# A change to a kernel

A Trainium2 kernel in raw Bass. Each change is traced through the code before it is run; then its result is given, and at the end why.

## The inputs

From the reference program:

~~~python
D_MODEL = 1024
BATCH = 1
SEQ = 256
DEPTH = 2
HEAD_DIM = 64
SWEEP_BLOCK = 128
RMS_EPS = 1e-6
NEG_INF = -1e30
MLA_HEADS = 8
MLA_Q_RANK = 256
MLA_KV_RANK = 128
MLA_NOPE = 64
MLA_ROPE = 32
MLA_V = 64
ROPE_THETA = 10000.0
SWA_HEADS = 8
SWA_KV_HEADS = 2
SWA_WINDOW = 128
MOBA_HEADS = 8
MOBA_BLOCK = 256
MOBA_TOPK = 3
SB_HEADS = 8
REL_BUCKETS = 32
REL_MAX_DIST = 2048
REL_HEADS = 8
N_GROUPS = 4
EXPERTS_PER_GROUP = 8
N_EXPERTS = N_GROUPS * EXPERTS_PER_GROUP
EXPERT_TOPK = 2
D_EXPERT = 256
MOE_CHUNK = 128
N_EVEN = (DEPTH + 1) // 2
N_ODD = DEPTH // 2
SWA_Q_W = SWA_HEADS * HEAD_DIM
SWA_KV_W = SWA_KV_HEADS * HEAD_DIM
IN_EVEN = MLA_Q_RANK + MLA_KV_RANK + MLA_ROPE + SWA_Q_W + 2 * SWA_KV_W
SPLIT_EVEN = (MLA_Q_RANK, MLA_Q_RANK + MLA_KV_RANK, MLA_Q_RANK + MLA_KV_RANK + MLA_ROPE,
              MLA_Q_RANK + MLA_KV_RANK + MLA_ROPE + SWA_Q_W,
              MLA_Q_RANK + MLA_KV_RANK + MLA_ROPE + SWA_Q_W + SWA_KV_W)
_drawn_inputs = setup_inputs
def setup_inputs(seed: int = 0) -> dict:
    key = jax.random.key(seed)
    k = jax.random.split(key, 21)
    f32 = jnp.float32
    nrm = lambda kk, shape, fan_in: jax.random.normal(kk, shape, f32) * fan_in ** -0.5
    gain = lambda kk, shape: 1.0 + 0.05 * jax.random.normal(kk, shape, f32)
    return {
        "x": jax.random.normal(k[0], (BATCH, SEQ, D_MODEL), f32),
        "norm_mix": gain(k[1], (DEPTH, D_MODEL)),
        "norm_ffn": gain(k[2], (DEPTH, D_MODEL)),
        "norm_final": gain(k[3], (D_MODEL,)),
        "rel_bias_table": 0.3 * jax.random.normal(k[4], (REL_BUCKETS, REL_HEADS), f32),
        "w_in_even": nrm(k[5], (N_EVEN, D_MODEL, IN_EVEN), D_MODEL),
        "g_mla_q": gain(k[6], (N_EVEN, MLA_Q_RANK)),
        "g_mla_kv": gain(k[7], (N_EVEN, MLA_KV_RANK)),
        "w_mla_qb": nrm(k[8], (N_EVEN, MLA_Q_RANK, MLA_HEADS * (MLA_NOPE + MLA_ROPE)), MLA_Q_RANK),
        "w_mla_kvb": nrm(k[9], (N_EVEN, MLA_KV_RANK, MLA_HEADS * (MLA_NOPE + MLA_V)), MLA_KV_RANK),
        "swa_sinks": 0.5 * jax.random.normal(k[10], (N_EVEN, SWA_HEADS), f32),
        "w_out_even": nrm(k[11], (N_EVEN, MIX_EVEN, D_MODEL), MIX_EVEN),
        "w_in_odd": nrm(k[12], (N_ODD, D_MODEL, IN_ODD), D_MODEL),
        "w_out_odd": nrm(k[13], (N_ODD, MIX_ODD, D_MODEL), MIX_ODD),
        "moe_w_group": nrm(k[14], (DEPTH, D_MODEL, N_GROUPS), D_MODEL),
        "moe_b_group": 0.01 * jax.random.normal(k[15], (DEPTH, N_GROUPS), f32),
        "moe_w_router": nrm(k[16], (DEPTH, D_MODEL, N_EXPERTS), D_MODEL),
        "moe_b_router": 0.01 * jax.random.normal(k[17], (DEPTH, N_EXPERTS), f32),
        "moe_w_gate": nrm(k[18], (DEPTH, N_EXPERTS, D_MODEL, D_EXPERT), D_MODEL),
        "moe_w_up": nrm(k[19], (DEPTH, N_EXPERTS, D_MODEL, D_EXPERT), D_MODEL),
        "moe_w_down": nrm(k[20], (DEPTH, N_EXPERTS, D_EXPERT, D_MODEL), D_EXPERT),
    }
def setup_inputs(seed=0):
    import zlib
    import numpy as np
    out = dict(_drawn_inputs(seed))
    spreads = {}
    factors = {'moe_b_group': 8.0, 'moe_b_router': 2.816}
    for name, (base, spread) in spreads.items():
        noise = np.random.default_rng([zlib.crc32(name.encode()), seed]).standard_normal(out[name].shape)
        drawn = base * np.exp(spread * noise) if base else spread * noise
        out[name] = __import__('jax').numpy.asarray(drawn.astype(out[name].dtype))
    for name, factor in factors.items():
        out[name] = (out[name] * factor).astype(out[name].dtype)
    return out
~~~

## The kernel

This version passes the check below. Parts that the changes do not touch are left out, as marked.

~~~python
from contextlib import ExitStack
import numpy as np
import concourse.bass as bass
from concourse import mybir
F32 = mybir.dt.float32
I32 = mybir.dt.int32
ALU = mybir.AluOpType
ACT = mybir.ActivationFunctionType
AX = mybir.AxisListType
P = 128
T = 256
TT = T // P
D = 1024
KD = D // P
HALF = D // 2
HEADS = 8
HD = 64
DEPTH = 2
EPS = 1e-6
NEG = -1e30
MLA_QR, MLA_KVR, ROPE = 256, 128, 32
MLA_SCALE = float(HD + ROPE) ** -0.5
HEAD_SCALE = float(HD) ** -0.5
WINDOW = 128
BUCKETS, MAX_DIST = 32, 2048
GROUPS, PER_GROUP = 4, 8
EXPERTS = GROUPS * PER_GROUP
FE = 256
SLOTS = 32
LOT = P // SLOTS
LOTS = EXPERTS // LOT
ROUNDS = T // SLOTS
BUILDS = LOTS + 1
RING = 6
SLOT_COLS = KD * HALF
BLK = T + P
def shape_constants():
    p = np.arange(P)[:, None]
    q = np.arange(P)
    t = np.arange(T)
    parts = {}
    parts["ident"] = (p == q[None]).astype(np.float32)
    parts["earlier"] = (p < q[None]).astype(np.float32)
    parts["ones"] = np.ones((P, P), np.float32)
    parts["stack"] = (p % SLOTS == np.arange(SLOTS)[None]).astype(np.float32)
    parts["iota"] = np.broadcast_to(q.astype(np.float32), (P, P))
    parts["first4"] = np.broadcast_to(np.arange(GROUPS, 0, -1, dtype=np.float32), (P, GROUPS))
    parts["first32"] = np.broadcast_to(np.arange(EXPERTS, 0, -1, dtype=np.float32), (P, EXPERTS))
    parts["slot0"] = np.broadcast_to(SLOTS * np.arange(EXPERTS, dtype=np.float32), (P, EXPERTS))
    parts["limits"] = np.broadcast_to(SLOTS * np.arange(1, ROUNDS, dtype=np.float32), (P, ROUNDS - 1))
    freqs = (np.float32(10000.0) ** (-np.arange(0, ROPE, 2, dtype=np.float32) / np.float32(ROPE))).astype(np.float32)
    ang = np.arange(T, dtype=np.float32)[None, :] * freqs[:, None]
    cos, sin = np.cos(ang).astype(np.float32), np.sin(ang).astype(np.float32)
    one = np.ones((HD, T), np.float32)
    parts["qrope"] = np.concatenate([one, cos, cos, sin, -sin])
    parts["kcos"] = np.concatenate([one, cos, cos, cos, cos])
    parts["ksin"] = np.concatenate([one, -sin, sin, sin, -sin])
    k2, k1 = t[None, :], q[None, :]
    parts["causal"] = np.concatenate([np.where(k2 <= p + P, 0.0, NEG), np.where(k1 <= p, 0.0, NEG)], 1)
    parts["strict"] = np.concatenate([np.where(k2 < p + P, 0.0, NEG), np.where(k1 < p, 0.0, NEG)], 1)
    carry = np.ones((P, BLK))
    carry[:, [T - 1, BLK - 1]] = 0.0
    parts["carry"] = carry
    at, n = {}, 0
    for name, a in parts.items():
        at[name] = (n, n + a.shape[1])
        n += a.shape[1]
    return np.ascontiguousarray(np.concatenate([np.asarray(a, np.float32) for a in parts.values()], 1)), at
def distance_constants():
    dist = T - 1 - np.arange(BLK)
# ... lines 71 to 81 left out
PAR = {}
# ... lines 83 to 87 left out
PAR_COLS = _n
class Banks:
    def __init__(self, nc, ctx):
        self.t = [ctx.enter_context(nc.psum_tensor(f"bank{i}", [P, 512], F32)) for i in range(8)]
        self.full = [ctx.enter_context(nc.semaphore(f"bank{i}_full")) for i in range(8)]
        self.free = [ctx.enter_context(nc.semaphore(f"bank{i}_free")) for i in range(8)]
        self.uses = [0] * 8
        self.at = {}
    def plan(self, key, bank):
        self.at[key] = (bank, self.uses[bank])
        self.uses[bank] += 1
    def begin(self, pe, key):
        b, n = self.at[key]
        if n:
            pe.wait_ge(self.free[b], n)
        return self.t[b]
    def written(self, ins, key):
        ins.then_inc(self.full[self.at[key][0]], 1)
    def read(self, eng, key):
        b, n = self.at[key]
        eng.wait_ge(self.full[b], n + 1)
        return self.t[b]
    def taken(self, eng, key):
        b, n = self.at[key]
        eng.wait_ge(self.free[b], n + 1)
    def release(self, ins, key):
        ins.then_inc(self.free[self.at[key][0]], 1)
class Steps:
    def __init__(self, sem):
        self.sem, self.n = sem, 0
    def __call__(self, eng, ins):
        self.n += 1
        ins.then_inc(self.sem, 1)
        eng.wait_ge(self.sem, self.n)
def trunk(nc, x, stream, kvb, router_w, params, table, consts, onehot, masks, w_gate, w_up, w_down, out, at):
    ctx = ExitStack()
    with ctx:
        def sb(name, shape, dt=F32):
            return ctx.enter_context(nc.sbuf_tensor(name, shape, dt))
        sems = {}
        def sem(name):
            if name not in sems:
                sems[name] = ctx.enter_context(nc.semaphore(name))
            return sems[name]
        B = Banks(nc, ctx)
        bank = B.t
        bias_rows = nc.dram_tensor("bias_rows", [2, HEADS, P * (BLK + 1)], F32, kind="Internal").ap()
# ... lines 135 to 137 left out
        rw = sb("rw", [P, DEPTH, KD, GROUPS + EXPERTS])
# ... lines 139 to 144 left out
        uT = sb("uT", [P, KD, T])
# ... lines 146 to 158 left out
        st = sb("st", [P, 16])
        lg = sb("lg", [P, TT, GROUPS + EXPERTS])
        mem = sb("mem", [P, TT, EXPERTS])
# ... lines 162 to 168 left out
        def view(tile, a, shape):
            flat = tile[:, :, :].rearrange("p a b -> p (a b)")[:, a:a + int(np.prod(shape))]
            names = " ".join("abc"[:len(shape)])
            sizes = dict(zip("abc"[1:], shape[1:]))
            return flat.rearrange(f"p ({names}) -> p {names}", **sizes) if len(shape) > 1 else flat
# ... lines 174 to 180 left out
        wT = view(v2, 3 * TT * P, [T])
        xg = view(bias, 0, [KD, P])
        part = view(bias, D, [2, 512])
        ys = view(bias, 2 * D, [2, HALF])
        def c(name, rows_=slice(0, P)):
            return con[rows_, at[name][0]:at[name][1]]
        def pcol(name, k=None):
            a, b = PAR[name]
            return par[:, a:b] if k is None else par[:, a + k:a + k + 1]
        ident, ones = c("ident"), c("ones")
        def win(s):
            return ring[:, s, :].rearrange("p (k n) -> p k n", k=KD)
        B.plan("rows", 7)
        upto = []
        for l in range(DEPTH):
            for b in range(4):
                B.plan(("uT", l, "mix", b), b)
            if l == 0:
                for i, b in enumerate((4, 5, 6, 7)):
                    B.plan(("low", i), b)
                for i in range(2):
                    B.plan(("swq", i), i)
                B.plan("swk", 2)
                B.plan("ssq", 4)
                B.plan("swv", 3)
                for i in range(4):
                    B.plan(("mq", i), (0, 1, 5, 6)[i])
                for i in range(4):
                    B.plan(("mk", i), (7, 2, 3, 4)[i])
                for i in range(TT):
                    B.plan(("mv", i), i)
            else:
                for i in range(12):
                    B.plan(("in1", i), (4 + i) % 8)
            for n in range(2 * HEADS):
                B.plan(("s", l, n), n % 3)
                B.plan(("t", l, n), 3 + n % 2)
                if n % 2 == 0:
                    B.plan(("o", l, n // 2), 5 + (n // 2) % 3)
            for i in range(4):
                B.plan(("out", l, i), i)
            for b in range(4):
                B.plan(("uT", l, "ffn", b), 4 + b)
            for tt in range(TT):
                B.plan(("route", l, tt), tt)
            B.plan(("rank", l), 2)
            upto.append(list(B.uses))
        moe1 = [2 + LOTS] * 4 + [3 + LOTS] * 2
        moe0 = [1] * RING
        land = {("in", 0): [0] * RING, ("moe", 0): [16] * RING,
                ("in", 1): [16 + 32 * LOTS] * RING, ("out", 1): [32 + 32 * LOTS] * RING,
                ("moe", 1): [32 + 32 * LOTS] * 4 + [48 + 32 * LOTS] * 2}
        def arrived(eng, phase, s):
            eng.wait_ge(sem(f"slot{s}_landed"), land[phase][s] + 16)
        class Set:
            def __init__(self, name, l, ring_base, land_base, own):
                self.name, self.l, self.free_base, self.land_base = name, l, ring_base, land_base
                self.sel_built = sem(f"{name}_sel_built")
                self.wsel_built = sem(f"{name}_wsel_built")
                self.sel_step = sem(f"{name}_sel_step")
                self.gathered = sem(f"{name}_gathered")
                self.x_ready = sem(f"{name}_x_ready")
                self.w_turned = sem(f"{name}_w_turned")
                self.w_ready = sem(f"{name}_w_ready")
                self.part_ready = sem(f"{name}_part_ready")
                self.summed = sem(f"{name}_summed")
                self.silu_ready = sem(f"{name}_silu_ready")
                self.h_ready = sem(f"{name}_h_ready")
                self.y_done = sem(f"{name}_y_done")
# ... lines 250 to 253 left out
                self.landed = [sem(f"{'more' + str(l) + '_' if own else ''}slot{s}_landed") for s in range(RING)]
                self.freed = [sem(f"{'more' + str(l) + '_' if own else ''}slot{s}_freed") for s in range(RING)]
        main = [Set("moe", l, [n - LOTS * l for n in (moe0, moe1)[l]],
                    [n - 32 * LOTS * l for n in land[("moe", l)]], False) for l in range(DEPTH)]
        more = [Set(f"more{l}", l, [1] * RING, [0] * RING, True) for l in range(DEPTH)]
        PLACING = 3
        AWAY = -65536.0
        def h_complete(eng, i):
            if i == 0:
                eng.wait_ge(sem("x_loaded"), 16 * TT)
            elif i % 2:
                for b in range(4):
                    B.taken(eng, ("out", i // 2, b))
            else:
                eng.wait_ge(sem(f"moe_added{i // 2 - 1}"), 1)
        def pv_done(eng, l, n):
            if n % 2 == 0:
                eng.wait_ge(sem(f"pv_even{l}"), n // 2 + 1)
            else:
                B.read(eng, ("o", l, n // 2))
        def swa_head(n):
            return (n - HEADS) // 2 + 4 * (n % 2)
        def in1_reads(eng, e, which):
            dst = ([qT[:, 2 * i:2 * i + 2, :] for i in (0, 1)] + [kT[:, 2 * i:2 * i + 2, :] for i in (0, 1)]
                   + [v1[:, i, :] for i in range(TT)]
                   + [qT[:, 4 + 2 * i:6 + 2 * i, :] for i in (0, 1)] + [kT[:, 4 + 2 * i:6 + 2 * i, :] for i in (0, 1)]
                   + [v2[:, i, :] for i in range(TT)])
            for i in range(12):
                if i % 2 == which:
                    src = B.read(eng, ("in1", i))
                    o = dst[i]
                    s = src[:, :] if i in (4, 5, 10, 11) else src[:, :].rearrange("p (c t) -> p c t", c=2)
                    if which:
                        ins = e.activation(o, s, ACT.Copy)
                    else:
                        ins = e.tensor_copy(o, s)
                    B.release(ins, ("in1", i))
        def act_lot(act, q, it):
            for e in range(LOT):
                act.wait_ge(q.freed[e], q.free_base[e] + 1 + it)
                if e >= 2:
                    act.wait_ge(q.summed, it * LOT + (e - 1))
                nc.scalar.activation(part[:, e % 2, :], bank[e % 2][:, :], ACT.Copy).then_inc(q.part_ready, 1)
            act.wait_ge(q.summed, it * LOT + LOT)
            nc.scalar.activation(sil[:, :, :], bank[2][:, 0:2 * P].rearrange("p (j s) -> p j s", j=2),
                                 ACT.Silu).then_inc(q.silu_ready, 1)
            act.wait_ge(q.y_done, it + 1)
            nc.scalar.activation(ys[:, 0, :], bank[4][:, :], ACT.Copy).then_inc(q.y0_ready, 1)
        def route(dve, V, l, step):
            NG = GROUPS
            def wide(a, n):
                return a.unsqueeze(2).broadcast_to([P, TT, n])
            for tt in range(TT):
                src = B.read(dve, ("route", l, tt))
                ins = V.tensor_tensor(lg[:, tt, :], src[:, 0:NG + EXPERTS], pcol(f"rbias{l}"), ALU.add)
                B.release(ins, ("route", l, tt))
            B.taken(dve, ("route", l, TT - 1))
            G, E = lg[:, :, 0:NG], lg[:, :, NG:]
            best = rt[:, 0, :, 0:8]
            def col(i):
                return best[:, :, i]
            step(dve, V.tensor_reduce(col(0), G, AX.X, ALU.max))
            V.tensor_tensor(rt[:, 1, :, 0:NG], G, wide(col(0), NG), ALU.subtract).then_inc(sem(f"glog_ready{l}"), 1)
            def first_max(x_, top, order, n_, tmp, mark):
                for tt in range(TT):
                    ins = V.scalar_tensor_tensor(out=tmp[:, tt, :], in0=x_[:, tt, :], scalar=best[:, tt, top:top + 1],
                                                 in1=order, op0=ALU.is_equal, op1=ALU.mult)
                step(dve, ins)
                step(dve, V.tensor_reduce(col(1), tmp, AX.X, ALU.max))
                step(dve, V.tensor_tensor(mark, tmp, wide(col(1), n_), ALU.is_equal))
            first_max(G, 0, c("first4"), NG, rt[:, 2, :, 0:NG], rt[:, 3, :, 0:NG])
            step(dve, V.tensor_scalar(rt[:, 2, :, 0:NG], rt[:, 3, :, 0:NG], 1.0, -NEG, ALU.subtract, ALU.mult))
            step(dve, V.tensor_tensor(rt[:, 4, :, :].rearrange("p t (g e) -> p t g e", g=NG),
                                      E.rearrange("p t (g e) -> p t g e", g=NG),
                                      rt[:, 2, :, 0:NG].unsqueeze(3).broadcast_to([P, TT, NG, PER_GROUP]), ALU.add))
            step(dve, V.tensor_reduce(col(2), rt[:, 4, :, :], AX.X, ALU.max))
            first_max(rt[:, 4, :, :], 2, c("first32"), EXPERTS, rt[:, 5, :, :], rt[:, 6, :, :])
            step(dve, V.scalar_tensor_tensor(out=rt[:, 4, :, :], in0=rt[:, 6, :, :], scalar=3.0 * NEG,
                                             in1=rt[:, 4, :, :], op0=ALU.mult, op1=ALU.add))
            step(dve, V.tensor_reduce(col(3), rt[:, 4, :, :], AX.X, ALU.max))
            first_max(rt[:, 4, :, :], 3, c("first32"), EXPERTS, rt[:, 5, :, :], rt[:, 7, :, :])
            V.tensor_tensor(mem[:, :, :], rt[:, 6, :, :], rt[:, 7, :, :], ALU.add).then_inc(sem("members"), 1)
            V.tensor_tensor(st[:, 10:12], col(3), col(2), ALU.subtract).then_inc(sem(f"gap_ready{l}"), 1)
            def marked(dst, i, values):
                for tt in range(TT):
                    ins = V.tensor_tensor_reduce(rt[:, 8 + i, tt, :], rt[:, 6 + i, tt, :], values(tt), 1.0, 0.0,
                                                 ALU.mult, ALU.add, dst[:, tt, i:i + 1])
                return ins
            for i in range(2):
                ins = marked(base, i, lambda tt: c("slot0"))
            step(dve, ins)
            dve.wait_ge(sem(f"gexp_ready{l}"), 1)
            step(dve, V.tensor_reduce(col(4), rt[:, 1, :, 0:NG], AX.X, ALU.add))
            dve.wait_ge(sem(f"gapexp_ready{l}"), 1)
            step(dve, V.scalar_tensor_tensor(out=col(5), in0=st[:, 12:14], scalar=1.0, in1=col(4),
                                             op0=ALU.add, op1=ALU.mult))
            step(dve, V.reciprocal(gate[:, :, 0], col(5)))
            step(dve, V.tensor_tensor(gate[:, :, 1], gate[:, :, 0], st[:, 12:14], ALU.mult))
            src = B.read(dve, ("rank", l))
            for i in range(2):
                marked(rank, i, lambda tt: src[:, tt * EXPERTS:(tt + 1) * EXPERTS])
            ins = V.tensor_reduce(st[:, 14:15], src[:, TT * EXPERTS:(TT + 1) * EXPERTS], AX.X, ALU.max)
            B.release(ins, ("rank", l))
            B.taken(dve, ("rank", l))
        def count_rounds(dve, V, l, step):
            step(dve, V.tensor_scalar(rt[:, 10, 0, 0:ROUNDS - 1], c("limits"), st[:, 14:15], None, ALU.is_lt))
            step(dve, V.tensor_reduce(st[:, 15:16], rt[:, 10, 0, 0:ROUNDS - 1], AX.X, ALU.add))
            V.tensor_scalar(nrounds[:, :], st[:, 15:16], 1.0, None, ALU.add).then_inc(sem(f"rounds_known{l}"), 1)
        def placing(V, later):
            over, pos, under = rt[:, 11, :, 0:2], rt[:, 12, :, 0:2], rt[:, 13, :, 0:2]
            V.tensor_scalar(over, rank[:, :, :], float(SLOTS), AWAY, ALU.is_ge, ALU.mult)
            ins = V.tensor_tensor(pos, base[:, :, :], rank[:, :, :], ALU.add)
            if later:
                yield V.tensor_scalar(under, rank[:, :, :], 0.0, AWAY, ALU.is_lt, ALU.mult)
                yield V.tensor_tensor(over, over, under, ALU.add)
            else:
                yield ins
            yield V.tensor_tensor(cur[:, :, :], pos, over, ALU.add)
        def place(dve, V, step):
            for ins in placing(V, False):
                step(dve, ins)
        def next_round(dve, V, l, r):
            s = sem(f"round_step{l}")
            n = (r - 1) * (PLACING + 1)
            V.tensor_scalar(rank[:, :, :], rank[:, :, :], float(SLOTS), None, ALU.subtract).then_inc(s, 1)
            dve.wait_ge(s, n + 1)
            for k, ins in enumerate(placing(V, True)):
                ins.then_inc(s, 1)
                dve.wait_ge(s, n + k + 2)
        def pick(dve, V, q, n):
            for tt in range(TT):
                ins = V.tensor_scalar(sel[:, tt, :], c("iota"), cur[:, tt, 0:1], None, ALU.is_equal)
            ins.then_inc(q.sel_step, 1)
            dve.wait_ge(q.sel_step, n * 2 + 1)
            for tt in range(TT):
                ins = V.scalar_tensor_tensor(out=sel[:, tt, :], in0=c("iota"), scalar=cur[:, tt, 1:2],
                                             in1=sel[:, tt, :], op0=ALU.is_equal, op1=ALU.add)
            ins.then_inc(q.sel_built, 1)
            for tt in range(TT):
                for i in range(2):
                    ins = V.tensor_scalar(wsel[:, 2 * tt + i, :], c("iota"), cur[:, tt, i:i + 1],
                                          gate[:, tt, i:i + 1], ALU.is_equal, ALU.mult)
            ins.then_inc(q.wsel_built, 1)
            dve.wait_ge(q.wsel_built, n + 1)
            V.tensor_scalar(cur[:, :, :], cur[:, :, :], float(P), None, ALU.subtract).then_inc(q.sel_step, 1)
            dve.wait_ge(q.sel_step, n * 2 + 2)
        def dve_lot(dve, V, q, it, n):
            l = q.l
            gain = par[:, PAR[f"gffn{l}"][0]:PAR[f"gffn{l}"][1]]
            for hf in range(2):
                dve.wait_ge(q.gathered, it * 2 + (hf + 1))
                ks = slice(4 * hf, 4 * hf + 4)
                V.tensor_tensor(xg[:, ks, :], bank[(3, 2)[hf]][:, :].rearrange("p (k s) -> p k s", k=4),
                                gain[:, ks].unsqueeze(2).broadcast_to([P, 4, P]), ALU.mult).then_inc(q.x_ready, 1)
            dve.wait_ge(q.w_turned, it + 1)
            V.tensor_copy(wT[:, :], bank[4][:, 0:T]).then_inc(q.w_ready, 1)
            pick(dve, V, q, n)
            dve.wait_ge(q.silu_ready, it + 1)
            V.tensor_tensor(hT[:, :, :], sil[:, :, :], bank[2][:, 2 * P:4 * P].rearrange("p (j s) -> p j s", j=2),
                            ALU.mult).then_inc(q.h_ready, 1)
            dve.wait_ge(q.freed[RING - 1], q.free_base[RING - 1] + 1 + it)
            V.tensor_copy(ys[:, 1, :], bank[5][:, :]).then_inc(q.y1_ready, 1)
            for hf in range(2):
                for tt in range(TT):
                    dve.wait_ge(q.combined, it * 4 + (2 * hf + tt + 1))
                    dst = h[:, tt, hf * HALF:(hf + 1) * HALF]
                    V.tensor_tensor(dst, dst, bank[6 + tt][:, :], ALU.add).then_inc(q.added, 1)
        def pe_lot(pe, q, it, n):
            def mm(o, lhsT, rhs, start, stop, **kw):
                return nc.tensor.matmul(o, lhsT, rhs, start=start, stop=stop, **kw)
            pe.wait_ge(q.sel_built, n + 1)
            for hf in range(2):
                for k in range(4):
                    for tt in range(TT):
                        src = u[:, tt, :].rearrange("p (d k) -> p k d", k=KD)[:, 4 * hf + k, :]
                        ins = mm(bank[(3, 2)[hf]][:, k * P:(k + 1) * P], src, sel[:, tt, :], tt == 0, tt == TT - 1)
                ins.then_inc(q.gathered, 1)
            pe.wait_ge(q.wsel_built, n + 1)
            for tt in range(TT):
                for i in range(2):
                    ins = mm(bank[4][:, tt * P:(tt + 1) * P], wsel[:, 2 * tt + i, :], ident, i == 0, i == 1)
            ins.then_inc(q.w_turned, 1)
            def total(e):
                pe.wait_ge(q.part_ready, it * LOT + (e + 1))
                for j in range(4):
                    ins = mm(bank[2][:, j * P + e * SLOTS:j * P + (e + 1) * SLOTS],
                             part[:, e % 2, j * P:(j + 1) * P], c("stack"), True, True)
                ins.then_inc(q.summed, 1)
            for e in range(LOT):
# ... lines 443 to 481 left out
            def up_loads(q, it, g):
                for e in range(LOT):
                    sp.wait_ge(q.freed[e], q.free_base[e] + it)
                    half = ring[:, e, :].rearrange("p (w n) -> p w n", w=2)
                    for w, src in enumerate((w_gate, w_up)):
                        one = src[q.l, bass.ds(g * LOT + e, 1)].rearrange("e (p k) f -> p (e k f)", k=KD)
                        sp.dma_start(half[:, w, :], one).then_inc(q.landed[e], 16)
            def down_loads(q, it, g):
                for pair in range(LOT // 2):
                    s = LOT + pair
                    sp.wait_ge(q.freed[s], q.free_base[s] + it)
                    half = ring[:, s, :].rearrange("p (e j n) -> p e j n", e=2, j=2)
                    for e in range(2):
                        one = w_down[q.l, bass.ds(g * LOT + 2 * pair + e, 1)]
                        sp.dma_start(half[:, e], one.rearrange("e (j p) d -> p (e j) d", p=P))\
                          .then_inc(q.landed[s], 16)
            def expert_loads(q, it, g):
                up_loads(q, it, g)
                down_loads(q, it, g)
            def more_rounds(l):
                sp.wait_ge(sem(f"rounds_known{l}"), 1)
                r_end = sp.value_load(nrounds[0:1, 0:1], min_val=1, max_val=ROUNDS)
                with sp.If(r_end > 1):
                    for s in range(RING):
                        sp.wait_ge(main[l].freed[s], main[l].free_base[s] + LOTS * (l + 1))
                    with sp.Fori(1, r_end) as r:
                        with sp.Fori(0, LOTS) as g:
                            expert_loads(more[l], (r - 1) * LOTS + g, g)
                    sp.wait_ge(sem(f"moe_added{l}"), 1)
                with sp.Else():
                    sp.nop()
# ... lines 513 to 544 left out
        def _(pool):
# ... lines 546 to 552 left out
            def spread(w):
                for seg, (a, n) in enumerate(((0, T), (T, P))):
                    src_ap = bass.AP(bias_rows.tensor, w * HEADS * P * (BLK + 1) + P - 1 + seg * P,
                                     [[BLK, P], [P * (BLK + 1), HEADS], [1, n]])
                    pool.dma_start(bias[:, :, a:a + n], src_ap).then_inc(sem("bias_ready"), 16)
# ... lines 558 to 560 left out
            src = [krt[HD:P, i, :].unsqueeze(1).broadcast_to([HD, HEADS, T]) for i in range(2)]
            nc.gpsimd.tensor_tensor(kT[HD:P, :, :], src[0], src[1], ALU.add).then_inc(sem("kr_ready"), 1)
            pool.wait_ge(sem("moe_added0"), 1)
            spread(1)
        @block.scalar
        def _(act):
# ... lines 567 to 569 left out
            act.dma_start(msk[:, :, :], masks).then_inc(sem("tab_loaded"), 16)
            act.dma_start(rw[:, :, :, :], router_w).then_inc(sem("par_loaded"), 16)
            def norm_half(i):
                act.wait_ge(sem("eps_ready"), 1)
                nc.scalar.activation(st[:, 6:7], st[:, 8:9], ACT.Sqrt)
                h_complete(act, i)
                act.wait_ge(sem("h_read"), i)
                nc.scalar.activation(junk[:, :], h[:, 0, :], ACT.Square,
                                     accum_out=st[:, 0:1]).then_inc(sem("ss_act"), 1)
                act.wait_ge(sem("ss_act"), i + 1)
                act.wait_ge(sem("ss_dve"), i + 1)
                nc.scalar.activation(st[:, 2:4], st[:, 0:2], ACT.Sqrt, bias=st[:, 8:9],
                                     scale=1.0 / D).then_inc(sem("std_ready"), 1)
            def normed_tile0(i):
                act.wait_ge(sem("rstd_ready"), i + 1)
                nc.scalar.activation(u[:, 0, :], h[:, 0, :], ACT.Copy, scale=st[:, 4:5])\
                  .then_inc(sem("u0_ready"), 1)
            def uT_banks(l, which):
                for b in (0, 2):
                    src = B.read(act, ("uT", l, which, b))
                    for j in range(2):
                        k = 2 * b + j
                        ins = nc.scalar.activation(uT[:, k, :], src[:, j * T:(j + 1) * T], ACT.Copy,
                                                   scale=pcol(f"g{which}{l}", k))
                    B.release(ins, ("uT", l, which, b))
            for l in range(DEPTH):
# ... lines 596 to 601 left out
                if l == 0:
# ... lines 603 to 612 left out
                    for i in range(4):
                        src = B.read(act, ("mk", i))
                        ins = nc.scalar.activation(kT[0:HD, 2 * i:2 * i + 2, :],
                                                   src[0:HD, :].rearrange("p (c t) -> p c t", c=2), ACT.Copy)
                        B.release(ins, ("mk", i))
                else:
                    in1_reads(act, nc.scalar, 1)
                for i in range(2 * HEADS + 2):
                    if i < 2 * HEADS:
                        j = i % 3
                        if l == 0 or i < HEADS:
                            act.wait_ge(sem(f"max_ready{l}"), i + 1)
                            if i >= 3:
                                B.read(act, ("t", l, i - 3))
                            nc.scalar.activation(pr[:, j, 0:T], sc[:, j, 0:T], ACT.Exp, bias=nm[:, j, 0:1],
                                                 accum_out=nm[:, j, 2:3])
                            ins = nc.scalar.activation(pr[:, j, T:BLK], sc[:, j, T:BLK], ACT.Exp,
                                                       bias=nm[:, j, 1:2], accum_out=nm[:, j, 3:4])
                            if l == 0 and i >= HEADS:
                                hh = swa_head(i)
                                ins = nc.scalar.activation(nm[:, j, 4:6], nm[:, j, 0:2], ACT.Exp,
                                                           bias=pcol("sinks", hh))
                            ins.then_inc(sem(f"exp_ready{l}"), 1)
                        else:
                            m = i - HEADS
                            B.taken(act, ("s", l, i))
                            B.read(act, ("t", l, i - 3))
                            step(act, nc.scalar.activation(pr[:, j, :], sc[:, j, :], ACT.Abs))
                            step(act, nc.scalar.activation(pr[:, j, :], pr[:, j, :], ACT.Exp, scale=-1.0))
                            nc.scalar.activation(pr[:, j, :], pr[:, j, :], ACT.Ln, bias=1.0)\
                              .then_inc(sem("ln_ready"), 1)
                    if l == 1 and HEADS <= i - 1 < 2 * HEADS:
                        n = i - 1
                        act.wait_ge(sem("tail_ready"), n - HEADS + 1)
                        nc.scalar.activation(pr[:, n % 3, :], sc[:, n % 3, :], ACT.Exp)\
                          .then_inc(sem("sb_ready"), 1)
                    if i >= 2:
                        n = i - 2
                        src = B.read(act, ("t", l, n))
                        if n >= 2:
                            pv_done(act, l, n - 2)
                        ins = nc.scalar.activation(pt[:, n % 2, :], src[:, 0:BLK], ACT.Copy)
                        B.release(ins, ("t", l, n))
                norm_half(2 * l + 1)
                normed_tile0(2 * l + 1)
                uT_banks(l, "ffn")
                act.wait_ge(sem(f"glog_ready{l}"), 1)
                nc.scalar.activation(rt[:, 1, :, 0:GROUPS], rt[:, 1, :, 0:GROUPS], ACT.Exp)\
                  .then_inc(sem(f"gexp_ready{l}"), 1)
                act.wait_ge(sem(f"gap_ready{l}"), 1)
                nc.scalar.activation(st[:, 12:14], st[:, 10:12], ACT.Exp).then_inc(sem(f"gapexp_ready{l}"), 1)
                with act.Fori(0, LOTS) as g:
                    act_lot(act, main[l], LOTS * l + g)
                act.wait_ge(sem(f"rounds_known{l}"), 1)
                r_end = act.value_load(nrounds[0:1, 0:1], min_val=1, max_val=ROUNDS)
                with act.If(r_end > 1):
                    with act.Fori(1, r_end) as r:
                        with act.Fori(0, LOTS) as g:
                            act_lot(act, more[l], (r - 1) * LOTS + g)
                with act.Else():
                    act.nop()
            norm_half(2 * DEPTH)
        @block.vector
        def _(dve):
            step = Steps(sem("dve_step"))
            V = nc.vector
            step(dve, V.memset(st[:, 8:9], EPS))
            V.memset(st[:, 9:10], 0.0).then_inc(sem("eps_ready"), 1)
            def bias_over_distances():
                dve.wait_ge(sem("con_loaded"), 16)
                dve.wait_ge(sem("par_loaded"), 32)
                dve.wait_ge(sem("tab_loaded"), 48)
                step(dve, V.tensor_scalar(nsink[:, :], pcol("sinks"), -1.0, None, ALU.mult))
                src = B.read(dve, "rows")
                for w in range(2):
                    ins = V.tensor_tensor(rows[:, w, :], src[0:HEADS, 0:BLK], msk[:, w, :], ALU.add)
                    if w == 0:
                        ins.then_inc(sem("rows_step"), 1)
                B.release(ins, "rows")
            def roots(i):
                h_complete(dve, i)
                V.tensor_tensor_reduce(u[:, 1, :], h[:, 1, :], h[:, 1, :], 1.0, 0.0, ALU.mult, ALU.add,
                                       st[:, 1:2]).then_inc(sem("ss_dve"), 1)
                dve.wait_ge(sem("std_ready"), i + 1)
                V.reciprocal(st[:, 4:6], st[:, 2:4]).then_inc(sem("rstd_ready"), 1)
                dve.wait_ge(sem("rstd_ready"), i + 1)
                dve.wait_ge(sem("ss_dve"), i + 1)
            def norm_turn(i, l, which):
                roots(i)
                V.tensor_scalar(u[:, 1, :], h[:, 1, :], st[:, 5:6], None, ALU.mult).then_inc(sem("u1_ready"), 1)
                if i == 0:
                    bias_over_distances()
# ... lines 705 to 714 left out
            for l in range(DEPTH):
# ... lines 716 to 824 left out
                with dve.If(r_end > 1):
                    with dve.Fori(1, r_end) as r:
# ... lines 827 to 830 left out
                        dve.wait_ge(more[l].added, r * (LOTS * 4))
                    V.memset(st[:, 9:10], 0.0).then_inc(sem(f"moe_added{l}"), 1)
                with dve.Else():
                    dve.wait_ge(main[l].added, LOTS * (l + 1) * 4)
                    V.memset(st[:, 9:10], 0.0).then_inc(sem(f"moe_added{l}"), 1)
            roots(2 * DEPTH)
            dve.wait_ge(sem("gfinal_loaded"), 16)
# ... lines 838 to 842 left out
        def _(pe):
            spent = []
            def carry(ins):
                if spent:
                    ins.then_inc(sem(f"slot{spent.pop()}_freed"), 1)
                return ins
            def mm(o, lhsT, rhs, start, stop, **kw):
                return carry(nc.tensor.matmul(o, lhsT, rhs, start=start, stop=stop, **kw))
            pe.wait_ge(sem("tab_loaded"), 48)
            o = B.begin(pe, "rows")
            B.written(mm(o[0:HEADS, 0:BLK], tab[:, :], hot[:, :], True, True), "rows")
            def turn_u(i, l, which):
                for tt in range(TT):
                    pe.wait_ge(sem(f"u{tt}_ready"), i + 1)
                    if i == 0 and tt == 0:
                        pe.wait_ge(sem("con_loaded"), 16)
                    for b in range(4):
                        o = B.begin(pe, ("uT", l, which, b)) if tt == 0 else bank[B.at[("uT", l, which, b)][0]]
                        for j in range(2):
                            src = u[:, tt, :].rearrange("p (d k) -> p k d", k=KD)[:, 2 * b + j, :]
                            ins = carry(nc.tensor.transpose(o[:, j * T + tt * P:j * T + (tt + 1) * P], src, ident))
                        if tt == TT - 1:
                            B.written(ins, ("uT", l, which, b))
            def turned(l, which, k):
                if k % 2 == 0:
                    B.taken(pe, ("uT", l, which, k // 2))
            def featured(o, w, cols, M, p0=0, first=None):
                for k in range(KD):
                    if first is not None:
                        turned(first, "mix", k)
                    ins = mm(o[p0:p0 + M, :], w[:, k, cols:cols + M], uT[:, k, :], k == 0, k == KD - 1)
                return ins
            def tokened(o, w, tt, cols, n):
                for k in range(KD):
                    ins = mm(o, uT[:, k, tt * P:(tt + 1) * P], w[:, k, cols:cols + n], k == 0, k == KD - 1)
                return ins
            def slot_freed(s):
                spent.append(s)
            for l in range(DEPTH):
# ... lines 882 to 961 left out
                def operands(n):
                    if l == 0 and n < HEADS:
                        return qT[:, n, :], kT[:, n, :]
                    p0 = HD * (n % 2)
                    if l == 0:
                        return swq[p0:p0 + HD, (n - HEADS) // 2, :], swk[p0:p0 + HD, :]
                    return qT[p0:p0 + HD, n // 2, :], kT[p0:p0 + HD, n // 2, :]
                def values(n, tt):
                    if l == 0 and n >= HEADS:
                        return v2[:, tt, HD * (n % 2):HD * (n % 2) + HD]
                    return (v1 if n < HEADS else v2)[:, tt, (n % HEADS) * HD:(n % HEADS + 1) * HD]
                for i in range(2 * HEADS + 3):
                    if i < 2 * HEADS:
                        q_, k_ = operands(i)
                        o = B.begin(pe, ("s", l, i))
                        mm(o[:, 0:T], q_[:, P:T], k_, True, True)
                        B.written(mm(o[:, T:BLK], q_[:, 0:P], k_[:, 0:P], True, True), ("s", l, i))
                    n = i - 2
                    if 0 <= n < 2 * HEADS:
# ... lines 981 to 983 left out
                        else:
                            pe.wait_ge(sem("sb_ready"), n - HEADS + 1)
                        o = B.begin(pe, ("t", l, n))
                        nc.tensor.transpose(o[:, 0:P], pr[:, j, T:BLK], ident)
                        nc.tensor.transpose(o[:, P:2 * P], pr[:, j, 0:P], ident)
                        ins = nc.tensor.transpose(o[:, 2 * P:3 * P], pr[:, j, P:2 * P], ident)
                        B.written(ins, ("t", l, n))
                    n = i - 3
                    if n >= 0:
                        B.taken(pe, ("t", l, n))
                        p0 = HD * (n % 2)
                        o = B.begin(pe, ("o", l, n // 2)) if n % 2 == 0 else bank[B.at[("o", l, n // 2)][0]]
                        mm(o[p0:p0 + HD, 0:T], values(n, 0), pt[:, n % 2, 0:T], True, True)
                        ins = mm(o[p0:p0 + HD, P:T], values(n, 1), pt[:, n % 2, T:BLK], False, True,
                                 skip_group_check=True)
                        if n % 2 == 0:
                            ins.then_inc(sem(f"pv_even{l}"), 1)
                        else:
                            B.written(ins, ("o", l, n // 2))
                for n in range(HEADS):
                    B.taken(pe, ("o", l, n))
                for i in range(4):
                    tt, hf = i // 2, i % 2
                    s = LOT + hf
                    if tt == 0:
                        arrived(pe, ("in", 0) if l == 0 else ("out", 1), s)
                    o = B.begin(pe, ("out", l, i))
                    for k in range(KD):
                        ins = mm(o[:, :], oT[:, k, tt * P:(tt + 1) * P], win(s)[:, k, :], k == 0, k == KD - 1)
                    B.written(ins, ("out", l, i))
                    if tt == 1:
                        slot_freed(s)
                turn_u(2 * l + 1, l, "ffn")
                outs = [B.begin(pe, ("route", l, tt)) for tt in range(TT)]
                for k in range(KD):
                    turned(l, "ffn", k)
                    for tt in range(TT):
                        ins = mm(outs[tt][:, 0:GROUPS + EXPERTS], uT[:, k, tt * P:(tt + 1) * P], rw[:, l, k, :],
                                 k == 0, k == KD - 1)
                        if k == KD - 1:
                            B.written(ins, ("route", l, tt))
                pe.wait_ge(sem("members"), l + 1)
                o = B.begin(pe, ("rank", l))
                mm(o[:, 0:EXPERTS], c("earlier"), mem[:, 0, :], True, True)
                mm(o[:, EXPERTS:2 * EXPERTS], ones, mem[:, 0, :], True, False)
                mm(o[:, EXPERTS:2 * EXPERTS], c("earlier"), mem[:, 1, :], False, True)
                mm(o[:, 2 * EXPERTS:3 * EXPERTS], ones, mem[:, 0, :], True, False)
                ins = mm(o[:, 2 * EXPERTS:3 * EXPERTS], ones, mem[:, 1, :], False, True)
                B.written(ins, ("rank", l))
                for b in range(8):
                    pe.wait_ge(B.free[b], upto[l][b])
                with pe.Fori(0, LOTS) as g:
                    pe_lot(pe, main[l], LOTS * l + g, BUILDS * l + g)
                pe.wait_ge(sem(f"rounds_known{l}"), 1)
                r_end = pe.value_load(nrounds[0:1, 0:1], min_val=1, max_val=ROUNDS)
                with pe.If(r_end > 1):
                    for s in range(RING):
                        pe.sem_inc(more[l].freed[s], 1)
                    pe.wait_ge(main[l].added, LOTS * (l + 1) * 4)
                    with pe.Fori(1, r_end) as r:
                        with pe.Fori(0, LOTS) as g:
                            pe_lot(pe, more[l], (r - 1) * LOTS + g, (r - 1) * BUILDS + g)
                with pe.Else():
                    pe.nop()
                pe.wait_ge(sem(f"moe_added{l}"), 1)
def _stream(inp):
    def cols(w, parts):
        return np.ascontiguousarray(np.concatenate([w[:, a:b] for a, b in parts], 1)).reshape(P, -1)
    w0 = inp["w_in_even"][0]
    kr = MLA_QR + MLA_KVR
# ... lines 1054 to 1056 left out
    slots = [cols(w0, [(0, kr), a, b, b, a, b, a, a, b])]
    heads = [(qs + HD * n, qs + HD * (n + 1)) for i in range(4) for n in (i, 4 + i)]
    slots.append(cols(w0, heads))
    ks = qs + HEADS * HD
    wq = inp["w_mla_qb"][0].reshape(2, P, HEADS, HD + ROPE)
    wq = np.concatenate([wq, wq[..., HD:]], -1).transpose(1, 0, 2, 3).reshape(P, -1)
    slots.append(np.concatenate([cols(w0, [(ks, ks + 256)]), wq], 1))
    wo = inp["w_out_even"][0].reshape(16, HD, D)
    order = list(range(8)) + [n for i in range(4) for n in (8 + i, 12 + i)]
    wo = wo[order].reshape(KD, P, D).transpose(1, 0, 2)
    slots += [wo[:, :, i * HALF:(i + 1) * HALF].reshape(P, -1) for i in range(2)]
    w1 = inp["w_in_odd"][0]
    slots += [cols(w1, [(512 * i, 512 * i + 512)]) for i in range(6)]
    wo = inp["w_out_odd"][0].reshape(KD, P, D).transpose(1, 0, 2)
    slots += [wo[:, :, i * HALF:(i + 1) * HALF].reshape(P, -1) for i in range(2)]
    return np.ascontiguousarray(np.stack(slots))
def kernel(**inputs):
# ... lines 1074 to 1076 left out
    consts, at = shape_constants()
# ... lines 1078 to 1080 left out
    def put(name, v):
        par[:, PAR[name][0]:PAR[name][1]] = v
# ... lines 1083 to 1090 left out
    rw = np.concatenate([inp["moe_w_group"], inp["moe_w_router"]], -1).reshape(DEPTH, P, KD, GROUPS + EXPERTS)
# ... lines 1092 to 1100 left out
    args = [nc.dram_tensor(k, v.shape, mybir.dt.from_np(v.dtype), kind="ExternalInput").ap() for k, v in arrays.items()]
    out = nc.dram_tensor("out", (1, T, D), F32, kind="ExternalOutput").ap()
# ... lines 1103 to 1106 left out
~~~

## The check

Each version is built for the chip and then run in the instruction-level simulator with its race detector on. The run must end, and the outputs must be finite and agree with the reference within bounds. A version can fail by a data race, a semaphore race, a deadlock, NaN or inf, wrong values, a read of memory that it has not written, or a refusal by the build. The simulator fills memory that was never written with NaN and refuses most reads of bytes that still belong to an earlier tile.

## Change 1, to the kernel above

~~~diff
--- before.py
+++ after.py
@@ -25,6 +25,7 @@
 BUCKETS, MAX_DIST = 32, 2048
 GROUPS, PER_GROUP = 4, 8
 EXPERTS = GROUPS * PER_GROUP
+NR = GROUPS + EXPERTS
 FE = 256
 SLOTS = 32
 LOT = P // SLOTS
@@ -221,8 +222,8 @@
                 B.plan(("out", l, i), i)
             for b in range(4):
                 B.plan(("uT", l, "ffn", b), 4 + b)
-            for tt in range(TT):
-                B.plan(("route", l, tt), tt)
+            B.plan(("route parts", l), 1)
+            B.plan(("route", l), 0)
             B.plan(("rank", l), 2)
             upto.append(list(B.uses))
         moe1 = [2 + LOTS] * 4 + [3 + LOTS] * 2
@@ -303,11 +304,15 @@
             NG = GROUPS
             def wide(a, n):
                 return a.unsqueeze(2).broadcast_to([P, TT, n])
-            for tt in range(TT):
-                src = B.read(dve, ("route", l, tt))
-                ins = V.tensor_tensor(lg[:, tt, :], src[:, 0:NG + EXPERTS], pcol(f"rbias{l}"), ALU.add)
-                B.release(ins, ("route", l, tt))
-            B.taken(dve, ("route", l, TT - 1))
+            src = B.read(dve, ("route parts", l))
+            V.tensor_copy(part[0:NR, 0, 0:T], src[0:NR, 0:T]).then_inc(sem("logits0_ready"), 1)
+            src = B.read(dve, ("route", l))
+            dve.sem_inc(B.free[B.at[("route parts", l)][0]], 1)
+            rb = pcol(f"rbias{l}").unsqueeze(1).broadcast_to([P, TT, NR])
+            ins = V.tensor_tensor(lg[:, :, :], src[:, 0:TT * HD].rearrange("p (t n) -> p t n", t=TT)[:, :, 0:NR],
+                                  rb, ALU.add)
+            B.release(ins, ("route", l))
+            B.taken(dve, ("route", l))
             G, E = lg[:, :, 0:NG], lg[:, :, NG:]
             best = rt[:, 0, :, 0:8]
             def col(i):
@@ -397,6 +402,7 @@
             dve.wait_ge(q.wsel_built, n + 1)
             V.tensor_scalar(cur[:, :, :], cur[:, :, :], float(P), None, ALU.subtract).then_inc(q.sel_step, 1)
             dve.wait_ge(q.sel_step, n * 2 + 2)
+            V.memset(st[:, 9:10], 0.0)
         def dve_lot(dve, V, q, it, n):
             l = q.l
             gain = par[:, PAR[f"gffn{l}"][0]:PAR[f"gffn{l}"][1]]
@@ -656,6 +662,9 @@
                 norm_half(2 * l + 1)
                 normed_tile0(2 * l + 1)
                 uT_banks(l, "ffn")
+                src = B.read(act, ("route parts", l))
+                nc.scalar.activation(part[0:NR, 0, T:2 * T], src[HD:HD + NR, 0:T], ACT.Copy)\
+                  .then_inc(sem("logits1_ready"), 1)
                 act.wait_ge(sem(f"glog_ready{l}"), 1)
                 nc.scalar.activation(rt[:, 1, :, 0:GROUPS], rt[:, 1, :, 0:GROUPS], ACT.Exp)\
                   .then_inc(sem(f"gexp_ready{l}"), 1)
@@ -1014,19 +1023,25 @@
                     if tt == 1:
                         slot_freed(s)
                 turn_u(2 * l + 1, l, "ffn")
-                outs = [B.begin(pe, ("route", l, tt)) for tt in range(TT)]
+                o = B.begin(pe, ("route parts", l))
                 for k in range(KD):
                     turned(l, "ffn", k)
-                    for tt in range(TT):
-                        ins = mm(outs[tt][:, 0:GROUPS + EXPERTS], uT[:, k, tt * P:(tt + 1) * P], rw[:, l, k, :],
-                                 k == 0, k == KD - 1)
-                        if k == KD - 1:
-                            B.written(ins, ("route", l, tt))
+                    p0 = HD * (k % 2)
+                    ins = mm(o[p0:p0 + NR, 0:T], rw[:, l, k, :], uT[:, k, :], k < 2, k >= KD - 2)
+                B.written(ins, ("route parts", l))
+                o = B.begin(pe, ("route", l))
+                pe.wait_ge(sem("logits0_ready"), l + 1)
+                pe.wait_ge(sem("logits1_ready"), l + 1)
+                for tt in range(TT):
+                    for which in range(2):
+                        ins = mm(o[:, tt * HD:tt * HD + NR], part[0:NR, 0, which * T + tt * P:which * T + (tt + 1) * P],
+                                 ident[0:NR, 0:NR], which == 0, which == 1)
+                B.written(ins, ("route", l))
                 pe.wait_ge(sem("members"), l + 1)
                 o = B.begin(pe, ("rank", l))
-                mm(o[:, 0:EXPERTS], c("earlier"), mem[:, 0, :], True, True)
-                mm(o[:, EXPERTS:2 * EXPERTS], ones, mem[:, 0, :], True, False)
-                mm(o[:, EXPERTS:2 * EXPERTS], c("earlier"), mem[:, 1, :], False, True)
+                both = mem[:, :, :].rearrange("p t e -> p (t e)")
+                mm(o[:, 0:2 * EXPERTS], c("earlier"), both, True, False)
+                mm(o[:, EXPERTS:2 * EXPERTS], ones, mem[:, 0, :], False, True)
                 mm(o[:, 2 * EXPERTS:3 * EXPERTS], ones, mem[:, 0, :], True, False)
                 ins = mm(o[:, 2 * EXPERTS:3 * EXPERTS], ones, mem[:, 1, :], False, True)
                 B.written(ins, ("rank", l))
~~~

### Trace

1. Hunks in order.
- `NR = GROUPS + EXPERTS` = 36.
- Plans: "route parts" on bank 1 and "route" on bank 0 replace two "route" keys on banks 0 and 1.
- `route`: DVE copies bank 1 partitions 0:36 to `part`, then reads bank 0. A `sem_inc` on `free[1]` and new semaphore `logits0_ready` are added.
- `pick`: trailing memset of `st[:, 9:10]`.
- ACT: copies bank 1 partitions 64:100 to `part[0:36, 0, 256:512]`, with `logits1_ready`.
- PE: router product is transposed and split by k parity, then summed and turned through `ident`. The rank product for `mem` is merged into one 64-column matmul.

2. Bank counts. The old plan used bank 0 once and bank 1 once per layer, and so does the new one. `upto` is appended after "rank", so its values do not change. The releases must match: bank 0 gets `B.release(ins, ("route", l))`, and bank 1 gets `dve.sem_inc(B.free[...][0], 1)`. That is one each per layer, so `pe.wait_ge(B.free[b], upto[l][b])` can be met.

3. Can the sequencer's `sem_inc` free bank 1 early? It follows `B.read(dve, ("route", l))`, which waits for `full[0]`. That count comes from PE's last route matmul, issued after waits for both `logits0_ready` and `logits1_ready` at l+1. Those increments sit on the DVE copy and the ACT copy. Both bank 1 readers are complete before the increment. Previous releases of bank 1 are also complete, because PE passed `B.begin(pe, ("route parts", l))`. No other increment can stand in for it.

4. Router matmul. `rw[:, l, k, :]` is [128,36] and `uT[:, k, :]` is [128,256], so the output is [36,256] at `p0` 0 or 64.
- k=0 starts partitions 0:36, and k=1 starts 64:100.
- k=2 to 5 accumulate.
- k=6 and 7 stop each half.

Does k=1's start erase k=0's bits? The Trainium skill's PSUM page says a start clears the bank only over the 32-partition quadrants written. k=0 covers quadrants 0 and 1, and k=1 covers 2 and 3. The sets are disjoint, so both partial sums survive. Start partition 64 is a legal column position, and 256 fp32 columns fit the bank.

5. DVE and ACT may read bank 1 at the same time. DVE takes 0:36 (quadrants 0 and 1), and ACT takes 64:100 (quadrants 2 and 3). The PSUM page states that different quadrants of one bank run clean. PE writes neither half then, since both readers wait for `full[1]`, raised by the k=7 matmul. The k=6 matmul precedes it, and the TensorE page says matmuls complete in program order. No collision follows.

6. Operands of the copies. Both write `part` in SBUF in fp32. ACT moves partitions 64:100 to 0:36. Start 64 leaves 64 partitions in reach, and the output starts at 0. `part` is [P,2,512], so columns 0:256 and 256:512 of index 0 are disjoint.

7. `part` aliases `bias` columns 1024:2048. Are old bias values still needed or in flight? Route parts come after `turn_u(2l+1)`, which needs the normalized h after the output projection, hence all attention heads. The bias-reading score work is therefore behind `full[1]`. Pool's `spread(1)` waits for `moe_added0`, after every layer 0 use of `part`. Layer 1's route comes after the heads that consume that load. The first later writer is `act_lot` with e=0. ACT has already passed `glog_ready`, raised by DVE after route's `full[0]`, so PE has finished reading `part`. This closes.

8. The turning matmuls. The stationary is `part[0:36, 0, 128 columns]` and the moving is `ident[0:36,0:36]`, so the output is [128,36].
- tt=0: columns 0:36 from `part` columns 0:128, then 256:384.
- tt=1: columns 64:100 from 128:256, then 384:512.

Each pair starts and stops. The start at tt=1 clears bits only, and the tt=0 sum is already complete. Unwritten partitions 36 and up of `part` are not operands. K=36 starts at partition 0.

9. DVE reads `src[:, 0:128]` as [P,2,64] cut to 36 columns, so the gap 36:64 is never read. `rb` is [P,36] broadcast to [P,2,36], matching `lg`. The bias enters once. `B.taken(dve, ("route", l))` waits for the single instruction that writes both halves of `lg`, which replaces the wait on the old last tile.

10. Deadlock test. PE waits for logits0 from DVE and logits1 from ACT. DVE and ACT wait only for `full[1]`, raised beforehand. ACT has already issued its `uT_banks` copies and reads `glog_ready` only later. `B.begin(pe, ("route", l))` needs only the "out" release of bank 0. Counts are 1 after layer 0 and 2 after layer 1. No cycle exists.

11. Memset in `pick`. `st[:, 9:10]` holds 0.0 already, and printed readers take columns 0:9 and 10:16. Could two memsets collide? Between consecutive picks, DVE waits for increments of its own later instructions, such as `wsel_built`. The `moe_added` memset follows a wait on `added`, raised by instructions after the last pick. The same engine writes the same value throughout. Some ACT lines are left out, but the printed MoE activations use no column 9. No count changes.

12. Rank. `mem` is [P,2,32], so `both` is 64 contiguous columns. The first matmul gives earlier·mem0 in 0:32 and earlier·mem1 in 32:64. The second adds ones·mem0 only in 32:64, which is the old sum in another order. These are small integers, exact in fp32. Its start is False and the bits are set by the first, so it adds. The next start at 64:96 clears bits, but both ranks are finished.

13. Does the missing stop on columns 0:32 matter? The PSUM page says the last flag has no observable effect on hardware. A builder or simulator group check exists, since the pv matmul passes `skip_group_check=True`, but that one accumulates into a group already stopped. Here the first matmul leaves the group open and the second, in the same bank, closes it. If the check tracks bytes rather than the bank, columns 0:32 would stay open when DVE reads them. The printed lines do not decide this, so it remains a risk rather than a finding.

14. Numerics. The even and odd k sums change only fp32 rounding, and the identity product adds little. A routing flip would need a near tie.

15. Weighing. No ordering, count or shape fault appeared. The riskiest new access is the concurrent read of bank 1 by two engines, closed by `src[HD:HD + NR, 0:T]` lying in quadrants 2 and 3. The open matmul group in "rank" is the residual doubt. The forecast is that the version passes.

Verdict before the run: it passes the check (chance of passing: 77 in 100).

### Result

The version passed the check.

## Why change 1 passed

A near version failed with a data race:

~~~text
PsumBankConflict: PSUM bank conflict (core 0): PE WRITE(bank0) and the earlier PE WRITE(bank0) both use PSUM bank 0, partitions 0-31, and nothing orders them: the earlier instruction is PE instruction #312 and engine PE is only synchronized with PE instructions through #310. PSUM collision: two Tensor Engine matmuls from different row tiles (stationary operands at SBUF partitions 0 and 64, tiling mode 64x128) write the same PSUM bank quadrant (partitions 0-127 and 0-127) without ordering. The PE array runs different row tiles of one tiling mode concurrently; on trn2 this is NRT error 1004 (PSUM_COLLISION) at 4 or more fp32 columns per matmul and silently wrong sums at 1-2 columns.
[cut]
~~~

From that version to this one (the hunks that bear on the fault; one other is left out):

~~~diff
--- before.py
+++ after.py
@@ -663,5 +664,5 @@
                 uT_banks(l, "ffn")
                 src = B.read(act, ("route parts", l))
-                nc.scalar.activation(part[HD:HD + NR, 0, 0:T], src[HD:HD + NR, 0:T], ACT.Copy)\
+                nc.scalar.activation(part[0:NR, 0, T:2 * T], src[HD:HD + NR, 0:T], ACT.Copy)\
                   .then_inc(sem("logits1_ready"), 1)
                 act.wait_ge(sem(f"glog_ready{l}"), 1)
@@ -1030,16 +1031,16 @@
                 B.written(ins, ("route parts", l))
                 o = B.begin(pe, ("route", l))
-                for which in range(2):
-                    pe.wait_ge(sem(f"logits{which}_ready"), l + 1)
-                    p0 = HD * which
-                    for tt in range(TT):
-                        ins = mm(o[:, tt * HD:tt * HD + NR], part[p0:p0 + NR, 0, tt * P:(tt + 1) * P],
-                                 ident[p0:p0 + NR, p0:p0 + NR], which == 0, which == 1, skip_group_check=True)
+                pe.wait_ge(sem("logits0_ready"), l + 1)
+                pe.wait_ge(sem("logits1_ready"), l + 1)
+                for tt in range(TT):
+                    for which in range(2):
+                        ins = mm(o[:, tt * HD:tt * HD + NR], part[0:NR, 0, which * T + tt * P:which * T + (tt + 1) * P],
+                                 ident[0:NR, 0:NR], which == 0, which == 1)
                 B.written(ins, ("route", l))
                 pe.wait_ge(sem("members"), l + 1)
                 o = B.begin(pe, ("rank", l))
-                mm(o[:, 0:EXPERTS], c("earlier"), mem[:, 0, :], True, True)
-                mm(o[:, EXPERTS:2 * EXPERTS], ones, mem[:, 0, :], True, False)
-                mm(o[:, EXPERTS:2 * EXPERTS], c("earlier"), mem[:, 1, :], False, True)
+                both = mem[:, :, :].rearrange("p t e -> p (t e)")
+                mm(o[:, 0:2 * EXPERTS], c("earlier"), both, True, False)
+                mm(o[:, EXPERTS:2 * EXPERTS], ones, mem[:, 0, :], False, True)
                 mm(o[:, 2 * EXPERTS:3 * EXPERTS], ones, mem[:, 0, :], True, False)
                 ins = mm(o[:, 2 * EXPERTS:3 * EXPERTS], ones, mem[:, 1, :], False, True)
~~~

The easiest place to break is the turning product into bank 0, where two stationary slices are summed into the same 36 columns. The near version read them from `part[p0:p0 + NR, 0, ...]` with `p0 = HD * which`, so the stationary operands started at partitions 0 and 64. The message names exactly those starts, tiling mode 64x128, and two unordered PE writes to bank 0. The pair is likely a `which` = 0 matmul and a `which` = 1 matmul. The near version's wait on `logits1_ready` orders PE after ACT's copy, not after PE's own earlier matmul.

The deciding rule is in the message and in the Trainium skill's PSUM page: different row tiles may not access one PSUM bank at the same time, and software must order them. In the passing version ACT writes `part[0:NR, 0, T:2 * T]`. All four matmuls take `part[0:NR, 0, ...]` against `ident[0:NR, 0:NR]`, so they share one row tile.

The router product into bank 1 alternates output starts 0 and 64, but its stationary `rw[:, l, k, :]` spans all 128 partitions. Those are different column tiles on disjoint quadrants, which the same page allows.

On a chip. No chip run of this version is shown, and a pass in the simulator leaves that open.

The trace in hindsight. The forecast was right, but the trace never asked the row-tile question. Step 8 has the deciding fact, "K=36 starts at partition 0", only as an operand remark, and step 15 calls the DVE and ACT reads of bank 1 the riskiest access. Recounted: 4 turning matmuls per layer, outputs at columns 0:36 and 64:100, and `part` columns 0:256 and 256:512. The result settles step 13 for build and simulator: the first rank matmul's columns 0:32, without a stop of their own, are accepted. It also settles step 14's near ties for the tested inputs. Step 7 leans on left-out score and load lines, and step 11 partly on left-out ACT lines.

To carry over. When partial products kept in separate SBUF slices are summed by matmuls into one PSUM bank, check the start partition of every stationary slice. In one tiling mode, starts such as 0 and 64 are different row tiles, and their PE writes to the same PSUM bank quadrant need ordering.
